# A change to a kernel

A Trainium2 kernel in raw Bass. Each change is traced through the code before it is run; then its result is given, and at the end why.

## The inputs

From the reference program:

~~~python
D_MODEL = 1024
BATCH = 1
SEQ = 256
DEPTH = 2
CTX_LEN = 256
GRID_W = 64
EPS = 1e-6
MLA_HEADS = 4
MLA_Q_RANK = 256
MLA_KV_RANK = 128
MLA_NOPE = 64
MLA_ROPE = 32
MLA_V = 64
ROPE_BASE = 10000.0
Q_BLOCK = 128
NA_HEADS = 4
NA_DIM = 64
NA_KR = 8
NA_KC = 16
ML_HEADS = 4
ML_QK = 64
ML_V = 128
ML_CHUNK = 128
N_EXPERTS = 16
D_EXPERT = 1024
EC_FACTOR = 2
MLA_W = MLA_HEADS * MLA_V
NA_W = NA_HEADS * NA_DIM
ML_W = ML_HEADS * ML_V
IN_SIZES = (MLA_Q_RANK, MLA_KV_RANK, MLA_ROPE,
            NA_W, NA_W, NA_W,
            ML_HEADS * ML_QK, ML_HEADS * ML_QK, ML_W, ML_W, 4 * ML_HEADS,
            3 * D_MODEL)
D_IN = sum(IN_SIZES)
kernel_name = 'hybrid_mla_natten_mlstm_ecmoe_diffusion'
_drawn_inputs = setup_inputs
def setup_inputs(seed: int = 0) -> dict:
    key = jax.random.key(seed)
    ks = iter(jax.random.split(key, 32))
    nrm = lambda shape, scale: jax.random.normal(next(ks), shape, jnp.float32) * scale
    L, D = DEPTH, D_MODEL
    f_bias = jnp.linspace(3.0, 6.0, ML_HEADS)
    gate_base = jnp.concatenate([jnp.zeros(ML_HEADS), f_bias, jnp.zeros(ML_HEADS), f_bias])
    return {
        'x': nrm((BATCH, SEQ, D), 1.0),
        'c': nrm((BATCH, D), 1.0),
        'ctx': nrm((BATCH, CTX_LEN, D), 1.0),
        'c_ctx': nrm((D,), 1.0),
        'w_mod': nrm((L, D, 6 * D), 0.5 * D ** -0.5),
        'b_mod': nrm((L, 6 * D), 0.02),
        'g_pre1': 1.0 + nrm((L, D), 0.02),
        'g_post1': 1.0 + nrm((L, D), 0.02),
        'g_pre2': 1.0 + nrm((L, D), 0.02),
        'g_post2': 1.0 + nrm((L, D), 0.02),
        'w_in': nrm((L, D, D_IN), D ** -0.5),
        'g_q': 1.0 + nrm((L, MLA_Q_RANK), 0.02),
        'g_kv': 1.0 + nrm((L, MLA_KV_RANK), 0.02),
        'w_uq': nrm((L, MLA_Q_RANK, MLA_HEADS, MLA_NOPE + MLA_ROPE), MLA_Q_RANK ** -0.5),
        'w_ukv': nrm((L, MLA_KV_RANK, MLA_HEADS, MLA_NOPE + MLA_V), MLA_KV_RANK ** -0.5),
        'rpb': nrm((L, NA_HEADS, 2 * NA_KR - 1, 2 * NA_KC - 1), 0.1),
        'b_ml_gates': gate_base + nrm((L, 4 * ML_HEADS), 0.1),
        'g_ml': 1.0 + nrm((L, ML_W), 0.02),
        'w_br_mla': nrm((L, MLA_W, D), MLA_W ** -0.5),
        'w_br_na': nrm((L, NA_W, D), NA_W ** -0.5),
        'w_br_ml': nrm((L, ML_W, D), ML_W ** -0.5),
        'w_out': nrm((L, D, D), D ** -0.5),
        'w_router': nrm((L, D, N_EXPERTS), D ** -0.5),
        'w_e1': nrm((L, N_EXPERTS, D, D_EXPERT), D ** -0.5),
        'w_e3': nrm((L, N_EXPERTS, D, D_EXPERT), D ** -0.5),
        'w_e2': nrm((L, N_EXPERTS, D_EXPERT, D), D_EXPERT ** -0.5),
    }
def setup_inputs(seed=0):
    import zlib
    import numpy as np
    out = dict(_drawn_inputs(seed))
    spreads = {}
    factors = {'g_post2': 3.091, 'g_q': 7.716, 'g_kv': 2.715, 'rpb': 5.281}
    for name, (base, spread) in spreads.items():
        noise = np.random.default_rng([zlib.crc32(name.encode()), seed]).standard_normal(out[name].shape)
        drawn = base * np.exp(spread * noise) if base else spread * noise
        out[name] = jnp.asarray(drawn.astype(out[name].dtype))
    for name, factor in factors.items():
        out[name] = (out[name] * factor).astype(out[name].dtype)
    return out
~~~

## The kernel

This version passes the check below. Parts that the changes do not touch are left out, as marked.

~~~python
from contextlib import ExitStack
import numpy as np
import concourse.bass as bass
from concourse import mybir
F32 = mybir.dt.float32
ALU = mybir.AluOpType
ACT = mybir.ActivationFunctionType
AX = mybir.AxisListType
P = 128
D = 1024
KD = D // P
CTX = 256
SEQ = 256
T = CTX + SEQ
EPS = 1e-6
NEG = -1e30
GRID_W = 64
HEADS = 4
# ... lines 19 to 21 left out
QK = NOPE + ROPE
NA_KR, NA_KC = 8, 16
RPB_R, RPB_C = 2 * NA_KR - 1, 2 * NA_KC - 1
ML_V = 128
N_EXP = 16
CAP = 32
GROUP = P // CAP
# ... lines 29 to 33 left out
MOD_GROUPS = [(l, g) for l in range(2) for g in range(3)]
# ... lines 35 to 46 left out
        self.streams = [0, 1] if n == 0 else [1]
        self.chunks = [2 * s + c for s in self.streams for c in range(2)]
# ... lines 49 to 51 left out
        self.ns = len(self.streams)
# ... lines 53 to 57 left out
        self.NW = D // self.NT
UNITS0, PAIRS0 = 32, 8
LAYER0 = dict(
    params_mg=16, params=64, wgp_ready=1, wuqr_ready=1, v_ones=1, rel_loaded=16 * 2 * HEADS, rel_mm=1, rel_turned=1, rel_ready=1,
    n1_rstd=4, n1_xn=4, n1_tr=KD, n1_lat=KD, n1_ctx=KD, n2_rstd=4, router_scaled=1, shift_ready=1, xt_lo=4, xt_hi=4, xt_act=4, xt_dve=4,
# ... lines 63 to 66 left out
    attn_v=UNITS0 // 2, attn_o=UNITS0 // 2, mg_gate=18, mg_sig=24, mg_branch=24, mg_used=24, merged=KD,
    wo_ready=16, wo_taken=16, g1_ready=4, g1_taken=4, g2_ready=4, g2_taken=4, post1_rstd=4, post2_rstd=4,
# ... lines 69 to 84 stand in the diff
            loads += [("mod", *MOD_GROUPS[1], k) for k in ks]
    loads += [("in", layer, C_CKV, C_NQ - C_CKV)]
    loads += [("in", layer, c, BLK) for c in (C_CQ, C_MO, C_MO + BLK)]
# ... lines 88 to 100 left out
def ring_loads(layer):
    return [w for w in weight_loads(layer) if w[0] != "branch"]
# ... lines 103 to 123 left out
GROUPS = N_EXP // GROUP
EXPERT_LOADS = []
# ... lines 126 to 130 left out
BASE = []
# ... lines 132 to 138 left out
SPARE_ORDER = [[8, 9, 10, 11, 12], [13, 14, 15], [8, 9, 10, 11], [12, 13, 14, 16], [17, 18, 15, 19]]
# ... lines 140 to 154 left out
def issue_order(l):
    order = [(w, None) for w in weight_loads(l)]
    experts = [(("expert", l, *a), j) for j, a in enumerate(EXPERT_LOADS)]
    def pick(js):
        return [experts[j] for j in js]
    if l == 0:
# ... lines 161 to 167 stand in the diff
def backbone(nc, x, c, ctx, c_ctx, w_mod, b_mod, g_pre1, g_post1, g_pre2, g_post2, w_in, g_q, g_kv, w_uq, w_ukv,
             rpb, b_ml_gates, g_ml, w_br_mla, w_br_na, w_br_ml, w_out, w_router, w_e1, w_e3, w_e2, rope, out):
    with ExitStack() as stack:
# ... lines 171 to 173 left out
        def sem(name):
            if name not in sems:
                sems[name] = stack.enter_context(nc.semaphore(name))
            return sems[name]
        layers = [Layer(0), Layer(1)]
        X = sb("X", 4, D)
# ... lines 180 to 184 left out
        ident = sb("ident", P)
# ... lines 186 to 204 left out
        pick = sb("pick", 2, 32)
        eps_t = sb("eps_t", 1)
        stat = sb("stat", 64)
# ... lines 208 to 210 left out
        def view(at, *dims):
            n = int(np.prod(dims))
            assert at + n <= ARENA, (at, dims)
            v = arena[:, at:at + n]
            if len(dims) == 1:
                return v
            names = "abcde"[:len(dims)]
            return v.rearrange(f"p ({' '.join(names)}) -> p {' '.join(names)}",
                               **{k: d for k, d in zip(names, dims)})
        hT = view(0, KD, T)
# ... lines 221 to 231 left out
        E = [view(14352 + 2048 * b, 4, T) for b in range(2)]
# ... lines 233 to 237 left out
        xn1 = view(12304, 4, D)
        junk1 = view(19968, D)
# ... lines 240 to 261 left out
        Ym = view(14336, 4, D)
        G1 = view(18432, 2, D)
        tmp1 = view(20480, D)
        junk_y = view(12288, D)
# ... lines 266 to 270 left out
        Yg = view(12288, 2, D)
# ... lines 272 to 279 stand in the diff
        lgT = view(22400, T)
        wk = [view(22400 + 256 * b, SEQ) for b in range(2)]
        GT = view(22400, 2, SEQ)
# ... lines 283 to 289 left out
        ps = stack.enter_context(nc.psum_tensor("ps", [P, 8, 512], F32))
        COL_C, COL_GQ, COL_GKV, COL_GML = 0, 16, 20, 22
        def mod_col(l, vec, k, s):
            return modT[:, l, vec // 2, k % 4, 2 * (vec % 2) + k // 4, s:s + 1]
        SH1, SC1, GT1, SH2, SC2, GT2 = range(6)
# ... lines 295 to 304 left out
        used = sem("weights_used")
# ... lines 306 to 308 left out
        def _(sp):
# ... lines 310 to 312 left out
            sp.dma_start(vrow[20:22, :], g_kv).then_inc(small, 16)
            sp.dma_start(vrow[22:30, :], g_ml.rearrange("l (k p) -> (l k) p", p=P)).then_inc(small, 16)
            sp.dma_start(rope_t[64:96, :, :], rope).then_inc(small, 16)
            for s, src in ((1, x), (0, ctx)):
                sp.dma_start(X[:, 2 * s:2 * s + 2, :], src.rearrange("a (c p) d -> p (a c) d", p=P)).then_inc(sem("x_loaded"), 16)
            def spare_free(l, name):
                if name[:3] == "mix" and name[3:].isdigit():
                    sp.wait_ge(sem("mg_branch"), before("mg_branch", l) + 24)
# ... lines 321 to 327 stand in the diff
                elif name == "old_rows":
                    sp.wait_ge(sem("mod_tr"), 6)
                elif name == "ya0":
                    if l:
                        sp.wait_ge(sem("mg_branch"), before("mg_branch", l) + 18)
                    else:
                        sp.wait_ge(sem("x_post1"), 2)
# ... lines 335 to 387 left out
                sp.wait_ge(sem("x_post2"), before("x_post2", 1) + s + 1)
# ... lines 389 to 391 left out
        def _(pool):
            done = [0]
            def own(ins):
                done[0] += 1
                ins.then_inc(sem("pool_own"), 1)
                pool.wait_ge(sem("pool_own"), done[0])
# ... lines 398 to 412 left out
                    pool.wait_ge(sem("mod_row"), o)
# ... lines 414 to 478 left out
            def gates_weights(l):
                if l:
                    pool.wait_ge(sem("x_post2"), 4)
                pool.wait_ge(sem("params_mg"), before("params_mg", l) + 16)
                own(pool.memset(gate_sum[:, :, :, :], 0.0))
                for d in range(2):
                    for f in range(2):
                        at = (2 * d + f) * HEADS
                        own(pool.tensor_copy(gate_sum[:, f, d, 0:HEADS], sum4[:, at:at + HEADS]))
                pool.nop().then_inc(sem("wgp_ready"), 1)
            def rope_weights(l):
                pool.wait_ge(sem("params"), before("params", l) + 64)
                for k in range(2):
                    q, r = (wuq[:, k, :, at:at + ROPE].rearrange("p h (a b i) -> p h a b i", a=2, b=2) for at in (NOPE, QK))
                    for b in range(2):
# ... lines 494 to 500 stand in the diff
                pool.wait_ge(sem("sc_ready"), before("sc_ready", l) + HEADS)
                for r in range(2):
                    for h in range(HEADS):
                        at = ((l * HEADS + h) * RPB_R + NA_KR - 1 - 2 - r) * RPB_C + NA_KC - GRID_W
                        src = bass.AP(rpb.tensor, at, [[1, GRID_W], [RPB_C, 6], [1, GRID_W]])
                        pool.dma_start(BT[64 * r:64 * r + 64, h, :, :], src).then_inc(sem("rel_loaded"), 16)
                pool.wait_ge(sem("rel_turned"), before("rel_turned", l) + 1)
                half = NA_KC // 2
# ... lines 509 to 535 left out
                pool.wait_ge(sem("mod_col"), 6 if l else 3)
# ... lines 537 to 567 left out
                        pool.memset(Ya[:, 4 - L.nt:4, :], 0.0).then_inc(sem("ya_added"), 1)
# ... lines 569 to 574 left out
        def _(pe):
# ... lines 576 to 581 left out
            def transpose(o, i, n):
                return pe.transpose(o, i, ident[0:n, 0:n])
            def mod_product(o, k):
                w = next_slot()
                for j in range(4):
                    mm = pe.matmul(ps[32 * j:32 * j + 32, 6, :], cT[:, k, :], w[:, 512 * j:512 * j + 512],
                                   start=k == 0, stop=k == KD - 1, skip_group_check=True)
                mm.then_inc(used, 1)
# ... lines 590 to 595 left out
                return len(mods)
# ... lines 597 to 611 stand in the diff
                        mod_turn(o)
            def mod_turn(o):
                l, g = MOD_GROUPS[o]
                src = mod_tmp[:, :] if g == 0 else gate_row(l, g)
                pe.wait_ge(sem("mod_row"), o + 1)
                if o:
                    pe.wait_ge(sem("mod_col"), o)
                for b in range(4):
# ... lines 620 to 639 stand in the diff
                    if k >= 2:
# ... lines 641 to 644 left out
                    mm.then_inc(sem("n1_tr"), 1)
# ... lines 646 to 674 left out
            for l, L in enumerate(layers):
                tq = L.tq
                if l == 0:
# ... lines 678 to 681 left out
                    for k in range(KD // 2):
                        mod_product(0, k)
                    first_turn()
                    for k in range(KD // 2, KD):
# ... lines 686 to 696 stand in the diff
                    assert i == pj[0]
                    pj[0] += 1
# ... lines 699 to 705 stand in the diff
                        mm = pe.matmul(ps[32 * b:32 * b + 32, PROJECTION_BANK[i], :], stationary(k), hT[:, k, :],
                                       start=k < 4, stop=k >= 4, skip_group_check=True)
# ... lines 708 to 812 left out
                    pe.wait_ge(sem("mod_row"), 2)
# ... lines 814 to 912 left out
                for jp in range(KD // 2):
                    wb = branches[jp % 2]
                    pe.wait_ge(sem(f"branch_landed_{jp % 2}"), 48 * (2 * l + jp // 2 + 1))
                    for m in range(3):
                        if jp:
                            wg = blk(next_slot())
                        for half in range(2):
# ... lines 920 to 927 left out
                            k0, src = ((0, aT["mla"]), (2, aT["na"]), (4, mT))[m]
                            nk_ = 4 if m == 2 else 2
                            freed = 0
                            for k in range(nk_):
                                if k == nk_ - 2 and half:
                                    freed = (1 if jp else 0) + mods_done(l, u)
                                mm = pe.matmul(ps[:, 3 + u % 3, tq], wb[:, k0 + k, cols], src[:, k, tq],
                                               start=k == 0, stop=k == nk_ - 1)
# ... lines 936 to 943 stand in the diff
                    for si, s in enumerate(L.streams):
                        for half in range(2):
                            g = si * 2 + half
# ... lines 947 to 949 left out
                            pe.matmul(ps[:, gate_bank(which, g), :], ident[:, r:r + 1].to_broadcast([P, P]), row,
                                      start=True, stop=True).then_inc(sem(f"g{which}_ready"), 1)
# ... lines 952 to 968 left out
                        pe.wait_ge(sem("mod_col"), 6 if l else 4)
# ... lines 970 to 1016 left out
                    pe.wait_ge(sem("mod_row"), 4)
# ... lines 1018 to 1030 left out
                M, NT, NW = L.M, L.NT, L.NW
# ... lines 1032 to 1035 left out
                        pe.wait_ge(sem("ya_added"), before("ya_added", l) + 1 + NB_ * (g - 1))
# ... lines 1037 to 1039 left out
                                pe.wait_ge(sem("mod_row"), 5)
# ... lines 1041 to 1049 left out
                        pe.wait_ge(sem("g2_taken"), before("g2_taken", l) + 2 * L.ns)
# ... lines 1051 to 1059 left out
                def scatter(g):
                    pe.wait_ge(sem("y_taken"), before("y_taken", l) + (g + 1) * GROUP)
                    pe.wait_ge(sem("gt_ready"), before("gt_ready", l) + g + 1)
                    pe.wait_ge(sem("ya_added"), before("ya_added", l) + 1 + NB_ * g)
                    for o in range(NB_):
                        si, c2, half = o // 4, (o // 2) % 2, o % 2
                        if o >= 4:
# ... lines 1067 to 1072 stand in the diff
                            x_at = 2 * (e // GROUP) + q // 2 + 1
                            pe.wait_ge(sem("xs_lat"), before("xs_lat", l) + x_at)
                            if L.ns == 2:
# ... lines 1076 to 1087 left out
                        mm.then_inc(used, 1)
                def turn_units(e):
                    pe.wait_ge(sem("hid_ready"), before("hid_ready", l) + e + 1)
                    for b in range(nb):
# ... lines 1092 to 1098 stand in the diff
                        w = next_slot().rearrange("p (k n) -> p k n", k=2)
# ... lines 1100 to 1107 left out
                for e in range(N_EXP + 1):
# ... lines 1109 to 1114 left out
                        pe.wait_ge(sem("ya_added"), before("ya_added", l) + 1 + NB_ * (GROUPS - 1))
                        spread_gate(2)
                    if at == 1 and g:
                        if l == 0 and g == 1:
                            pe.wait_ge(sem("mod_col"), 5)
# ... lines 1120 to 1122 left out
                    if at == 3:
                        turn_gates(g)
                        if l == 0 and g == 0:
# ... lines 1126 to 1136 stand in the diff
            def own(ins):
                done[0] += 1
                ins.then_inc(sem("act_own"), 1)
                act.wait_ge(sem("act_own"), done[0])
            def copy(o, i):
                return act.activation(o, i, ACT.Copy)
            def rstd(o, i, n):
                own(act.activation(o, i, ACT.Ln, bias=eps_t[:, 0:1], scale=1.0 / n))
                return act.activation(o, o, ACT.Exp, scale=-0.5)
            def exp_ln():
                act.preload_act_table_set("natural_log_exp_and_others")
            def mod_cols(o):
                l, g = MOD_GROUPS[o]
                act.wait_ge(sem("mod_tr"), o + 1)
                src = ps[:, 7, :].rearrange("p (b j r) -> p b j r", b=4, r=32)[:, :, :, 0:2]
                copy(modT[:, l, g, :, :, :], src).then_inc(sem("mod_col"), 1)
# ... lines 1153 to 1165 stand in the diff
                assert i == pj[0]
                pj[0] += 1
                act.wait_ge(sem("proj_ready"), i + 1)
                return ps[:, PROJECTION_BANK[i], :]
            def took(ins):
                ins.then_inc(sem("proj_taken"), 1)
# ... lines 1172 to 1178 left out
            for s, at in ((1, 0), (0, 8)):
                ins = copy(cT[:, :, s:s + 1], vcol[:, at:at + 8].rearrange("p (k a) -> p k a", a=1))
            ins.then_inc(sem("vcol_ready"), 1)
            exp_ln()
            for l, L in enumerate(layers):
# ... lines 1184 to 1194 stand in the diff
                    mod_cols(0)
                    act.wait_ge(sem("mod_col"), 1)
                    act.wait_ge(sem("raw_ctx"), KD)
                    for k in range(KD):
                        v = hT[:, k, 0:CTX]
# ... lines 1200 to 1207 stand in the diff
                b = bank(l, "gate_rows")
                for p0, row in ((0, rI), (64, rF)):
                    act.activation(row[p0:p0 + 32, :], b[p0:p0 + 32, :], ACT.Identity, bias=bml[p0:p0 + 32, l:l + 1])
                    ins = act.activation(row[p0 + 32:p0 + 64, :].rearrange("p (s t) -> p s t", s=2)[:, :, ::-1],
                                         b[p0 + 32:p0 + 64, :].rearrange("p (s t) -> p s t", s=2), ACT.Identity,
                                         bias=bml[p0 + 32:p0 + 64, l:l + 1])
# ... lines 1214 to 1242 left out
                act.wait_ge(sem("act_own"), done[0])
# ... lines 1244 to 1289 left out
                for i in range(nu + 1):
                    if i < nu:
# ... lines 1292 to 1295 left out
                        act.activation(Pa[i % 2][:, 0:n_], ps[:, i % 2, 0:n_], ACT.Exp, bias=stat[:, 32 + i % 2:33 + i % 2],
                                       accum_out=stat[:, 34 + i % 2:35 + i % 2]).then_inc(sem("attn_exp"), 1)
# ... lines 1298 to 1304 left out
                for u in range(24):
                    if u >= 3:
                        act.wait_ge(sem("mg_used"), before("mg_used", l) + u - 2)
                    if u >= 6:
# ... lines 1309 to 1324 stand in the diff
                    for nb in range(4):
# ... lines 1326 to 1329 left out
                        copy(Ym[:, t, nb * BLK:(nb + 1) * BLK], ps[:, o % 6, 0:BLK]).then_inc(sem("wo_taken"), 1)
                        o += 1
                    if j == 0:
                        if l == 0:
# ... lines 1334 to 1340 stand in the diff
                        .then_inc(sem("xt_act"), 1)
                def parts_taken(j):
                    cols = slice(L.chunks[j] * P, (L.chunks[j] + 1) * P)
                    act.wait_ge(sem("logit_parts"), before("logit_parts", l) + j + 1)
                    copy(lgT[:, cols], ps[:, 2, cols]).then_inc(sem("lgT_ready"), 1)
# ... lines 1346 to 1388 left out
                for e in range(N_EXP + 1):
                    if e < N_EXP:
                        act.wait_ge(used, expert_load(l, e, 0, 3) + 1)
                        if e:
                            act.wait_ge(sem("hid_ready"), before("hid_ready", l) + e)
                        act.activation(sghs[l][:, 0:NW], ps[:, 0, 0:NW], ACT.Silu).then_inc(sem("silu"), 1)
# ... lines 1395 to 1400 stand in the diff
                    if at == 1 and g + 1 < GROUPS:
                        scale_rows(g + 1)
                    if at == 2 and g + 1 < GROUPS and L.ns == 2:
                        gathered_ctx(g + 1)
                    if at == 3:
                        act.wait_ge(sem("gt_tr"), before("gt_tr", l) + g + 1)
                        copy(GT[:, 0:L.ns, :], ps[:, 4, 0:256 * L.ns].rearrange("p (s t) -> p s t", s=L.ns))\
                            .then_inc(sem("gt_ready"), 1)
# ... lines 1409 to 1417 stand in the diff
            def own(ins):
                done[0] += 1
                ins.then_inc(sem("dve_own"), 1)
                dve.wait_ge(sem("dve_own"), done[0])
# ... lines 1422 to 1428 stand in the diff
                dve.wait_ge(sem("mod_rows_ready"), o + 1)
                own(dve.tensor_tensor(dst, ps[:, 6, :], b_row[:, :], ALU.add))
# ... lines 1431 to 1437 stand in the diff
                if done_:
# ... lines 1439 to 1445 stand in the diff
                    else:
                        ins = dve.tensor_scalar(acc[s], w_slot(n), cT[:, k, s:s + 1], None, ALU.mult)
                ins.then_inc(sem("mod_part"), 1)
            def mod4_part(k):
                s_ = f"mix{k % 4}"
                w = spare_slots[s_]
                dve.wait_ge(sem(f"weights_landed_{s_}"), 16 * (k // 4 + 1))
                dve.wait_ge(sem("mod_part"), 3 * KD + k)
                for j in range(4):
                    cols = slice(512 * j, 512 * j + 512)
                    if k:
                        ins = dve.scalar_tensor_tensor(out=mod4_acc[j], in0=w[:, cols], scalar=cT[:, k, 1:2], in1=mod4_acc[j],
                                                       op0=ALU.mult, op1=ALU.add)
# ... lines 1459 to 1484 stand in the diff
                    mod_row(0)
                    dve.wait_ge(sem("mod_col"), 1)
                    dve.wait_ge(sem("raw_lat"), KD)
                    for k in range(KD):
# ... lines 1489 to 1497 stand in the diff
                dve.wait_ge(sem("proj_taken"), pj_index(l, "gate_rows") + 1)
                fg = slice(64, 128)
                dve.scalar_tensor_tensor(out=rA[fg, :], in0=rF[fg, :], scalar=-1.0, in1=rF[fg, :],
                                         op0=ALU.mult, op1=ALU.max).then_inc(sem("abs_f"), 1)
# ... lines 1502 to 1647 left out
                for u in range(24):
# ... lines 1649 to 1654 left out
                    else:
# ... lines 1656 to 1658 left out
                        ins = dve.tensor_tensor(dst, dst, tmp_m[:, tq], ALU.add)
                        if m == 2:
                            ins.then_inc(sem("merged"), 1)
# ... lines 1662 to 1669 stand in the diff
                    mod_row(3)
                def post(which, j, t, Y, G, tmp):
                    s = t // 2
                    if t % 2 == 0:
                        dve.wait_ge(sem(f"g{which}_taken"), before(f"g{which}_taken", l) + 2 * L.streams.index(s) + 2)
                    dve.wait_ge(sem(f"post{which}_rstd"), before(f"post{which}_rstd", l) + j + 1)
                    own(dve.scalar_tensor_tensor(out=tmp, in0=Y[:, t, :], scalar=stat[:, 40 + t:41 + t], in1=G[:, s, :],
                                                 op0=ALU.mult, op1=ALU.mult))
                    dve.tensor_tensor(X[:, t, :], X[:, t, :], tmp, ALU.add).then_inc(sem(f"x_post{which}"), 1)
                    dve.wait_ge(sem(f"x_post{which}"), before(f"x_post{which}", l) + j + 1)
                ns = L.ns
# ... lines 1681 to 1760 left out
                def scatter_add(g):
                    for o in range(NB_):
                        si, c2, half = o // 4, (o // 2) % 2, o % 2
                        y = Ya[:, 2 * L.streams[si] + c2, half * 512:(half + 1) * 512]
                        dve.wait_ge(sem("scattered"), before("scattered", l) + g * NB_ + (o + 1))
                        dve.tensor_tensor(y, y, ps[:, 4 + o % 4, :], ALU.add).then_inc(sem("ya_added"), 1)
                gathered_lat(0)
                for e in range(N_EXP + 1):
# ... lines 1769 to 1775 left out
                    if e < N_EXP:
                        dve.wait_ge(sem("silu"), before("silu", l) + e + 1)
                        dve.wait_ge(used, expert_load(l, e, 1, 3) + 1)
                        dve.tensor_tensor(hids[l][:, 0:NW], sghs[l][:, 0:NW], ps[:, 1, 0:NW], ALU.mult)\
                            .then_inc(sem("hid_ready"), 1)
# ... lines 1781 to 1800 stand in the diff
    return 6 + g % 2 if which == 1 else 4 + g
# ... lines 1802 to 1815 left out
def y_piece(L, j):
    return (j % 2, (j // 2) * L.NW) if L.ns == 2 else (0, j * L.NW)
# ... lines 1818 to 1838 left out
~~~

## The check

Each version is built for the chip and then run in the instruction-level simulator with its race detector on. The run must end, and the outputs must be finite and agree with the reference within bounds. A version can fail by a data race, a semaphore race, a deadlock, NaN or inf, wrong values, a read of memory that it has not written, or a refusal by the build. The simulator fills memory that was never written with NaN and refuses most reads of bytes that still belong to an earlier tile.

## Change 1, to the kernel above

~~~diff
--- before.py
+++ after.py
@@ -69,16 +69,16 @@
     x_post1=4, x_post2=4, logit_parts=4, lgT_ready=4, logits=4, logits_used=4, lg_shift=1, lg_exp=1, aff_ready=1, affT_tr=1, rank_ready=1, rank_tr=1,
     hot_ready=16, rows_scaled=16, weighted=4, gathered=16, gt_tr=4, gt_ready=4, xs_lat=8, xs_ctx=8, silu=N_EXP,
     hid_ready=N_EXP, hid_tr=N_EXP, hidT_ready=N_EXP, y_taken=N_EXP,
-    scattered=32, ya_added=33,
+    scattered=32, ya_added=25, ya_kept=1,
 )
 def before(name, l):
     return LAYER0[name] * l
-SUMMED = {2: 6, 3: 15}
+SUMMED = [{2: 6, 3: 15}, {5: 6}]
 FIRST_SUMMED = [(0, 1), (2,), (3,), (4, 5), (6, 7), (), ()]
 def mods_summed(l, u):
-    return [(o, u - first) for o, first in SUMMED.items() if l == 0 and first <= u < first + KD]
+    return [(o, u - first) for o, first in SUMMED[l].items() if first <= u < first + KD]
 def weight_loads(layer):
-    loads = [("mod", *MOD_GROUPS[5 if layer else 0], k) for k in range(KD)]
+    loads = [("mod", *MOD_GROUPS[0], k) for k in range(KD)] if layer == 0 else []
     for c, ks in zip((C_MQ, C_MK, C_MV, C_MV + BLK, C_NQ, C_NK, C_NV), FIRST_SUMMED):
         loads.append(("in", layer, c, BLK))
         if layer == 0:
@@ -161,7 +161,7 @@
         mods = [(("mod4", l, k), None) for k in range(KD)]
         order += mods[:4] + experts[:4] + mods[4:] + pick(SPARE_ORDER[0]) + experts[4:8] + pick(SPARE_ORDER[1]) + experts[16:]
         return order
-    return order[:-4] + pick(SPARE_ORDER[2][:3]) + order[-4:] + pick(SPARE_ORDER[2][3:]) + experts[:4] + pick(SPARE_ORDER[3]) + \
+    return order[:-4] + pick(SPARE_ORDER[2][:2]) + order[-4:] + pick(SPARE_ORDER[2][2:]) + experts[:4] + pick(SPARE_ORDER[3]) + \
         experts[4:8] + pick(SPARE_ORDER[4]) + experts[20:]
 def expert_load(l, e, m, q):
     return BASE[l] + len(ring_loads(l)) + EXPERT_LOADS.index((e, m, q))
@@ -272,8 +272,8 @@
         Ya = view(14336, 4, D)
         sghs, hids, hidTs = ([view(18432 + 512 * b, 512), view(18432 + 256 * b, 256)] for b in range(3))
         G2s = [view(8192, 2, D), view(7168, 2, D)]
-        tmp2s = [view(10240, D), view(9216, D)]
         junk2 = view(18432, D)
+        diag = view(19456, 4, P)
         aff = view(22016, 4, N_EXP)
         lg = view(22080, 4, N_EXP)
         affT = view(22144, SEQ)
@@ -321,7 +321,7 @@
                     if l == 0:
                         sp.wait_ge(sem("mod_part"), 3 * KD + 4 + int(name[3:]) + 1)
                 elif name == "ctx_rows":
-                    sp.wait_ge(sem("n1_xn"), before("n1_xn", l) + 4)
+                    sp.wait_ge(sem("h1_tr"), 2 * 2)
                 elif name == "mixer_consts":
                     sp.wait_ge(sem("roped"), before("roped", l) + 1)
                     sp.wait_ge(sem("proj_ready"), pj_index(l, "v3") + 1)
@@ -494,7 +494,10 @@
                         own(pool.tensor_copy(r[:, :, :, b, :], q[:, :, :, 1 - b, :]))
                 pool.nop().then_inc(sem("wuqr_ready"), 1)
             def v_ones(l):
-                pool.wait_ge(sem("n1_tr"), before("n1_tr", l) + KD)
+                if l:
+                    pool.wait_ge(sem("x_post2"), 4)
+                else:
+                    pool.wait_ge(sem("n1_tr"), KD)
                 pool.memset(mv1[:, :, :, ML_V:ML_V + 1], 1.0).then_inc(sem("v_ones"), 1)
                 pool.wait_ge(sem("v_ones"), before("v_ones", l) + 1)
             def rel_bias(l):
@@ -597,15 +600,16 @@
             def mod_sum(o, acc):
                 pe.wait_ge(sem("mod_part"), KD * o)
                 pe.wait_ge(sem("mod_row"), o)
-                for s in range(2):
+                streams = mod_streams(o)
+                for s in streams:
                     for j in range(4):
                         mm = pe.matmul(ps[32 * j:32 * j + 32, 6, :], pick[:, s, :], acc[s][:, 512 * j:512 * j + 512],
-                                       start=s == 0, stop=s == 1, skip_group_check=True)
+                                       start=s == streams[0], stop=s == 1, skip_group_check=True)
                 mm.then_inc(sem("mod_summed"), 1)
-            def merge_mods(u):
-                if u == 7:
+            def merge_mods(l, u):
+                if l == 0 and u == 7:
                     mod_turn(1)
-                for o, first in SUMMED.items():
+                for o, first in SUMMED[l].items():
                     if u == first + KD:
                         mod_sum(o, mod_acc)
                     if u == first + KD + 2:
@@ -620,20 +624,6 @@
                     cols = slice(128 * b, 128 * b + 128) if g == 0 else paired(b)
                     mm = transpose(ps[:, 7, 128 * b:128 * b + 128], src[:, cols], P)
                 mm.then_inc(sem("mod_tr"), 1)
-            def norm_turn(l, which, src, chunks):
-                n = f"n{which}"
-                pe.wait_ge(sem(f"{n}_xn"), before(f"{n}_xn", l) + len(chunks))
-                for k in range(KD):
-                    if k >= 2:
-                        pe.wait_ge(sem(f"{n}_lat"), before(f"{n}_lat", l) + k - 1)
-                        if 0 in chunks:
-                            pe.wait_ge(sem(f"{n}_ctx"), before(f"{n}_ctx", l) + k - 1)
-                    for t in chunks:
-                        mm = transpose(ps[:, 2 * (t // 2) + k % 2, (t % 2) * P:(t % 2 + 1) * P], src[:, t, k * P:(k + 1) * P], P)
-                    mm.then_inc(sem(f"{n}_tr"), 1)
-                pe.wait_ge(sem(f"{n}_lat"), before(f"{n}_lat", l) + KD)
-                if 0 in chunks:
-                    pe.wait_ge(sem(f"{n}_ctx"), before(f"{n}_ctx", l) + KD)
             def first_turn():
                 pe.wait_ge(sem("n1_xn"), 4)
                 for k in range(KD):
@@ -686,11 +676,15 @@
                         mod_product(0, k)
                     mod_turn(0)
                 else:
-                    for k in range(KD):
-                        mod_product(5, k)
-                if l:
-                    norm_turn(l, 1, xn1, range(4))
-                    mod_turn(5)
+                    for t in range(4):
+                        pe.wait_ge(sem("diag_ready"), t + 1)
+                        for k in range(KD):
+                            mm = pe.matmul(ps[:, post_bank(t) + k // 4, k % 4 * P:(k % 4 + 1) * P], X[:, t, k * P:(k + 1) * P],
+                                           diag[:, t, :], start=True, stop=True)
+                            if k % 4 == 3:
+                                mm.then_inc(sem("h1_tr"), 1)
+                    pe.wait_ge(sem("h1_act"), 3)
+                    pe.wait_ge(sem("h1_dve"), 5)
                 pe.wait_ge(sem("wgp_ready"), before("wgp_ready", l) + 1)
                 def parts_of(name, stationary, ready):
                     i = pj_index(l, name)
@@ -699,7 +693,7 @@
                     if BANK_USED_BY[i] is not None:
                         pe.wait_ge(sem("proj_taken"), BANK_USED_BY[i] + 1)
                     for k in range(KD):
-                        if ready:
+                        if ready and l == 0:
                             pe.wait_ge(sem("n1_lat"), before("n1_lat", l) + k + 1)
                             pe.wait_ge(sem("n1_ctx"), before("n1_ctx", l) + k + 1)
                         b = k % 4
@@ -936,8 +930,7 @@
                                 if freed and k == nk_ - 2:
                                     mm.then_inc(used, freed)
                             mm.then_inc(sem("mg_branch"), 1)
-                            if l == 0:
-                                merge_mods(u)
+                            merge_mods(l, u)
                             u += 1
                 def spread_gate(which):
                     row = gate_row(l, which)
@@ -1067,6 +1060,21 @@
                             pe.wait_ge(sem("ya_added"), before("ya_added", l) + NB_ * g + (o - 4 + 2))
                         pe.matmul(ps[:, 4 + o % 4, :], GT[:, si, c2 * P:(c2 + 1) * P], Yg[:, si, half * 512:(half + 1) * 512],
                                   start=True, stop=True).then_inc(sem("scattered"), 1)
+                def sums_into_banks(os):
+                    for o in os:
+                        si, c2, half = o // 4, (o // 2) % 2, o % 2
+                        mm = pe.matmul(ps[:, final_bank(L, o), :], ident[:, :],
+                                       Ya[:, 2 * L.streams[si] + c2, half * 512:(half + 1) * 512],
+                                       start=True, stop=False, skip_group_check=True)
+                def last_scatter():
+                    pe.wait_ge(sem("y_taken"), before("y_taken", l) + N_EXP)
+                    pe.wait_ge(sem("y_half"), l + 1)
+                    for o in range(NB_):
+                        si, c2, half = o // 4, (o // 2) % 2, o % 2
+                        if o == 7:
+                            sums_into_banks((7,))
+                        pe.matmul(ps[:, final_bank(L, o), :], GT[:, si, c2 * P:(c2 + 1) * P], Yg[:, si, half * 512:(half + 1) * 512],
+                                  start=False, stop=True, skip_group_check=True).then_inc(sem("scattered"), 1)
                 def expert_in(e, m):
                     for q in range(4):
                         if e % GROUP == 0 and m == 0:
@@ -1092,7 +1100,11 @@
                         mm = transpose(ps[:, 2, b * P:(b + 1) * P], hids[l][:, paired(b)], P)
                     mm.then_inc(sem("hid_tr"), 1)
                 def expert_out(e):
+                    if e == N_EXP - 1 and L.ns == 2:
+                        sums_into_banks((4, 5))
                     pe.wait_ge(sem("hidT_ready"), before("hidT_ready", l) + e + 1)
+                    if e == N_EXP - 1 and L.ns == 2:
+                        sums_into_banks((6,))
                     if e:
                         pe.wait_ge(sem("y_taken"), before("y_taken", l) + e)
                     for q in range(4):
@@ -1126,11 +1138,14 @@
                             mod_turn(4)
                     if e < N_EXP:
                         expert_in(e, 1)
+                    if e == N_EXP - 1:
+                        pe.wait_ge(sem("gt_ready"), before("gt_ready", l) + GROUPS)
+                        pe.wait_ge(sem("g2_taken"), before("g2_taken", l) + 2 * L.ns)
+                        pe.wait_ge(sem("ya_added"), before("ya_added", l) + 1 + NB_ * (GROUPS - 1))
+                        sums_into_banks(range(4))
                     if e:
                         expert_out(e - 1)
-                scatter(GROUPS - 1)
-                if l == 0:
-                    pe.wait_ge(sem("ya_added"), 8 * GROUPS + 1)
+                last_scatter()
         @block.scalar
         def _(act):
             done = [0]
@@ -1153,13 +1168,14 @@
             def norm_stat(which, t, junk):
                 own(act.activation(junk, X[:, t, :], ACT.Square, accum_out=stat[:, t:t + 1]))
                 rstd(stat[:, t:t + 1], stat[:, t:t + 1], D).then_inc(sem(f"n{which}_rstd"), 1)
-            def norm_ctx(l, which, dst):
-                n = f"n{which}"
-                sc, sh = ((SC1, SH1), (SC2, SH2))[which - 1]
-                for k in range(KD):
-                    act.wait_ge(sem(f"{n}_tr"), before(f"{n}_tr", l) + k + 1)
-                    act.activation(dst[:, k, 0:CTX], ps[:, k % 2, 0:CTX], ACT.Identity, bias=mod_col(l, sh, k, 0),
-                                   scale=mod_col(l, sc, k, 0)).then_inc(sem(f"{n}_ctx"), 1)
+            def h1_bank(t, b):
+                act.wait_ge(sem("h1_tr"), 2 * t + b + 1)
+                s_ = t // 2
+                for i in range(4):
+                    k = 4 * b + i
+                    ins = act.activation(hT[:, k, t * P:(t + 1) * P], ps[:, post_bank(t) + b, i * P:(i + 1) * P], ACT.Identity,
+                                         bias=mod_col(1, SH1, k, s_), scale=mod_col(1, SC1, k, s_))
+                ins.then_inc(sem("h1_act"), 1)
             pj = [0]
             def bank(l, name):
                 i = pj_index(l, name)
@@ -1184,11 +1200,8 @@
                 tq, nt = L.tq, L.nt
                 if l == 0:
                     act.wait_ge(sem("x_loaded"), 32)
-                for t in range(4):
-                    if l:
-                        act.wait_ge(sem("x_post2"), t + 1)
-                    norm_stat(1, t, junk1)
-                if l == 0:
+                    for t in range(4):
+                        norm_stat(1, t, junk1)
                     for k in range(KD):
                         act.wait_ge(sem("n1_tr"), k + 1)
                         copy(hT[:, k, 0:CTX], ps[:, k % 2, 0:CTX]).then_inc(sem("raw_ctx"), 1)
@@ -1200,8 +1213,8 @@
                         act.activation(v, v, ACT.Identity, bias=mod_col(0, SH1, k, 0), scale=mod_col(0, SC1, k, 0))\
                             .then_inc(sem("n1_ctx"), 1)
                 else:
-                    norm_ctx(l, 1, hT)
-                    mod_cols(5)
+                    for t in range(1, 4):
+                        h1_bank(t, 1)
                 took_plain(gate_parts, bank(l, "gate_parts"))
                 took_plain(mq[:, 0, tq], bank(l, "mq0")[:, tq])
                 act.wait_ge(sem("bml_loaded"), 128)
@@ -1309,16 +1322,18 @@
                         act.wait_ge(sem("mg_gate"), before("mg_gate", l) + u - 5)
                     src = early[u] if u < 6 else ps[:, u % 3, :]
                     act.activation(sg_m[u % 3][:, tq], src[:, tq], ACT.Sigmoid).then_inc(sem("mg_sig"), 1)
-                    if l == 0 and u in (8, 17):
-                        mod_cols(1 if u == 8 else 2)
+                    if l == 0 and u == 8:
+                        mod_cols(1)
+                    if u == 17:
+                        mod_cols(5 if l else 2)
                 exp_ln()
                 def gate_rows_taken(which, G):
                     for si, s in enumerate(L.streams):
                         for half in range(2):
                             act.wait_ge(sem(f"g{which}_ready"), before(f"g{which}_ready", l) + 2 * si + half + 1)
                             copy(G[:, s, 512 * half:512 * half + 512], ps[:, gate_bank(which, 2 * si + half), :]).then_inc(sem(f"g{which}_taken"), 1)
-                def post_stat(which, t, Y, junk):
-                    own(act.activation(junk, Y[:, t, :], ACT.Square, accum_out=stat[:, 40 + t:41 + t]))
+                def post_stat(which, t, y, junk):
+                    own(act.activation(junk, y, ACT.Square, accum_out=stat[:, 40 + t:41 + t]))
                     rstd(stat[:, 40 + t:41 + t], stat[:, 40 + t:41 + t], D).then_inc(sem(f"post{which}_rstd"), 1)
                 o = 0
                 for j, t in enumerate(L.chunks):
@@ -1334,7 +1349,7 @@
                             mod_cols(3)
                         gate_rows_taken(1, G1)
                     act.wait_ge(sem("wo_taken"), before("wo_taken", l) + o)
-                    post_stat(1, t, Ym, junk_y)
+                    post_stat(1, t, Ym[:, t, :], junk_y)
                 def rows_turned(j):
                     act.wait_ge(sem("xt_lo"), before("xt_lo", l) + j + 1)
                     copy(XTs[l][:, L.chunks[j], 0:4, :], ps[:, 4 * (j % 2), :].rearrange("p (k t) -> p k t", k=4))\
@@ -1395,6 +1410,12 @@
                     if e:
                         act.wait_ge(sem("hid_tr"), before("hid_tr", l) + e)
                         copy(hidTs[l][:, 0:NW], ps[:, 2, 0:NW]).then_inc(sem("hidT_ready"), 1)
+                    if e == N_EXP:
+                        act.wait_ge(used, expert_load(l, N_EXP - 1, 2, 3) + 1)
+                        for j in range(2, 4):
+                            si, at = y_piece(L, j)
+                            ins = copy(Yg[3 * CAP:4 * CAP, si, at:at + NW], ps[j * CAP:(j + 1) * CAP, 3, 0:NW])
+                        ins.then_inc(sem("y_half"), 1)
                     g, at = divmod(e, GROUP)
                     if e == N_EXP - 2:
                         gate_rows_taken(2, G2s[l])
@@ -1409,9 +1430,25 @@
                         if l == 0 and g == 0:
                             mod_cols(4)
                 exp_ln()
-                for j, t in enumerate(L.chunks):
-                    act.wait_ge(sem("ya_added"), before("ya_added", l) + 4 * L.ns * (GROUPS - 1) + 2 * (j + 1) + 1)
-                    post_stat(2, t, Ya, junk2)
+                def post_last(j):
+                    act.wait_ge(sem("scattered"), before("scattered", l) + 4 * L.ns * (GROUPS - 1) + 2 * (j + 1))
+                    b = final_bank(L, 2 * j)
+                    post_stat(2, L.chunks[j], ps[:, b:b + 2, :].rearrange("p b n -> p (b n)"), junk2)
+                def stat_next(t):
+                    act.wait_ge(sem("x_post2"), t + 1)
+                    norm_stat(1, t, junk1)
+                if l == 0:
+                    post_last(0)
+                    post_last(1)
+                    stat_next(0)
+                    post_last(2)
+                    stat_next(1)
+                    post_last(3)
+                    stat_next(2)
+                    stat_next(3)
+                else:
+                    post_last(0)
+                    post_last(1)
         @block.vector
         def _(dve):
             done = [0]
@@ -1422,7 +1459,7 @@
             def mod_row(o):
                 l, g = MOD_GROUPS[o]
                 dst = mod_tmp[:, :] if g == 0 else gate_row(l, g)
-                if 1 <= o <= 4:
+                if o:
                     dve.wait_ge(sem("mod_summed"), o)
                 else:
                     dve.wait_ge(used, mod_loaded(o))
@@ -1431,7 +1468,8 @@
                 dve.scalar_tensor_tensor(out=dst, in0=dst, scalar=one_add[:, g:g + 1], in1=g_row[:, :],
                                          op0=ALU.add, op1=ALU.mult).then_inc(sem("mod_row"), 1)
             def mod_part(o, k):
-                n = ring_loads(0).index(("mod", *MOD_GROUPS[o], k))
+                lw = 1 if o == 5 else 0
+                n = BASE[lw] + ring_loads(lw).index(("mod", *MOD_GROUPS[o], k))
                 done_ = KD * (o - 1) + k
                 acc = first_acc if o == 1 else mod_acc
                 dve.wait_ge(landed(n), 16 * USE[n])
@@ -1439,7 +1477,7 @@
                     dve.wait_ge(sem("mod_part"), done_)
                 if k == 0 and o > 1:
                     dve.wait_ge(sem("mod_summed"), o - 1)
-                for s in range(2):
+                for s in mod_streams(o):
                     if k:
                         ins = dve.scalar_tensor_tensor(out=acc[s], in0=w_slot(n), scalar=cT[:, k, s:s + 1], in1=acc[s],
                                                        op0=ALU.mult, op1=ALU.add)
@@ -1459,26 +1497,26 @@
                     else:
                         ins = dve.tensor_scalar(mod4_acc[j], w[:, cols], cT[:, k, 1:2], None, ALU.mult)
                 ins.then_inc(sem("mod_part"), 1)
-            def norm_rows(l, which, j, t, dst):
-                n = f"n{which}"
-                dve.wait_ge(sem(f"{n}_rstd"), before(f"{n}_rstd", l) + j + 1)
-                a, b = dst[:, t, :], X[:, t, :]
-                if which == 2:
-                    a, b = a.rearrange("p (q k i) -> p q k i", q=4, k=2), b.rearrange("p (q i k) -> p q k i", q=4, k=2)
-                dve.tensor_scalar(a, b, stat[:, t:t + 1], None, ALU.mult).then_inc(sem(f"{n}_xn"), 1)
-            def norm_lat(l, which, hdst):
-                n = f"n{which}"
-                sc, sh = ((SC1, SH1), (SC2, SH2))[which - 1]
-                for k in range(KD):
-                    dve.wait_ge(sem(f"{n}_tr"), before(f"{n}_tr", l) + k + 1)
-                    dve.tensor_scalar(hdst[:, k, CTX:T], ps[:, 2 + k % 2, 0:SEQ], mod_col(l, sc, k, 1), mod_col(l, sh, k, 1),
-                                      ALU.mult, ALU.add).then_inc(sem(f"{n}_lat"), 1)
+            def norm_rows(t):
+                dve.wait_ge(sem("n1_rstd"), t + 1)
+                dve.tensor_scalar(xn1[:, t, :], X[:, t, :], stat[:, t:t + 1], None, ALU.mult).then_inc(sem("n1_xn"), 1)
+            def diagonal(t):
+                dve.wait_ge(sem("n1_rstd"), before("n1_rstd", 1) + t + 1)
+                dve.tensor_scalar(diag[:, t, :], ident[:, :], stat[:, t:t + 1], None, ALU.mult).then_inc(sem("diag_ready"), 1)
+            def h1_bank(t, b):
+                dve.wait_ge(sem("h1_tr"), 2 * t + b + 1)
+                s_ = t // 2
+                for i in range(4):
+                    k = 4 * b + i
+                    ins = dve.tensor_scalar(hT[:, k, t * P:(t + 1) * P], ps[:, post_bank(t) + b, i * P:(i + 1) * P],
+                                            mod_col(1, SC1, k, s_), mod_col(1, SH1, k, s_), ALU.mult, ALU.add)
+                ins.then_inc(sem("h1_dve"), 1)
             dve.wait_ge(sem("consts_ready"), 1)
             for l, L in enumerate(layers):
                 tq, nt = L.tq, L.nt
-                for t in range(4):
-                    norm_rows(l, 1, t, t, xn1)
                 if l == 0:
+                    for t in range(4):
+                        norm_rows(t)
                     for k in range(KD):
                         dve.wait_ge(sem("n1_tr"), k + 1)
                         dve.tensor_copy(hT[:, k, CTX:T], ps[:, 2 + k % 2, 0:SEQ]).then_inc(sem("raw_lat"), 1)
@@ -1489,9 +1527,6 @@
                         v = hT[:, k, CTX:T]
                         dve.tensor_scalar(v, v, mod_col(0, SC1, k, 1), mod_col(0, SH1, k, 1), ALU.mult, ALU.add)\
                             .then_inc(sem("n1_lat"), 1)
-                else:
-                    mod_row(5)
-                    norm_lat(l, 1, hT)
                 if l == 0:
                     for k in FIRST_SUMMED[0]:
                         mod_part(1, k)
@@ -1662,8 +1697,8 @@
                             dve.wait_ge(sem("merged"), before("merged", l) + 2 * jp + half + 1)
                         else:
                             own(ins)
-                    if l == 0 and u == 15:
-                        mod_row(2)
+                    if u == 15:
+                        mod_row(5 if l else 2)
                     for o, k in mods_summed(l, u):
                         mod_part(o, k)
                 if l == 0:
@@ -1781,20 +1816,49 @@
                     if e:
                         ee = (e - 1) % GROUP
                         dve.wait_ge(used, expert_load(l, e - 1, 2, 3) + 1)
-                        for j in range(4):
+                        for j in range(4 if e < N_EXP else 2):
                             si, at = y_piece(L, j)
                             ins = dve.tensor_copy(Yg[ee * CAP:(ee + 1) * CAP, si, at:at + NW],
                                                   ps[j * CAP:(j + 1) * CAP, 3, 0:NW])
                         ins.then_inc(sem("y_taken"), 1)
-                scatter_add(GROUPS - 1)
-                dve.wait_ge(sem("ya_added"), before("ya_added", l) + NB_ * GROUPS + 1)
-                for j, t in enumerate(L.chunks):
-                    post(2, j, t, Ya, G2s[l], tmp2s[l])
+                def scaled(j):
+                    t = L.chunks[j]
+                    if j % 2 == 0:
+                        dve.wait_ge(sem("g2_taken"), before("g2_taken", l) + j + 2)
+                    dve.wait_ge(sem("scattered"), before("scattered", l) + NB_ * (GROUPS - 1) + 2 * (j + 1))
+                    b = final_bank(L, 2 * j)
+                    own(dve.tensor_tensor(Ya[:, t, :], ps[:, b:b + 2, :].rearrange("p b n -> p (b n)"), G2s[l][:, t // 2, :], ALU.mult))
+                def residual(j):
+                    t = L.chunks[j]
+                    dve.wait_ge(sem("post2_rstd"), before("post2_rstd", l) + j + 1)
+                    dve.scalar_tensor_tensor(out=X[:, t, :], in0=Ya[:, t, :], scalar=stat[:, 40 + t:41 + t], in1=X[:, t, :],
+                                             op0=ALU.mult, op1=ALU.add).then_inc(sem("x_post2"), 1)
+                for j in range(2):
+                    scaled(j)
+                    residual(j)
                 if l == 0:
-                    dve.wait_ge(sem("x_post2"), 4)
+                    diagonal(0)
+                    scaled(2)
+                    residual(2)
+                    scaled(3)
+                    diagonal(1)
+                    h1_bank(0, 0)
+                    residual(3)
+                    diagonal(2)
+                    h1_bank(0, 1)
+                    h1_bank(1, 0)
+                    diagonal(3)
+                    h1_bank(2, 0)
+                    h1_bank(3, 0)
 def mod_loaded(o):
-    l = 1 if o == 5 else 0
-    return BASE[l] + ring_loads(l).index(("mod", *MOD_GROUPS[o], KD - 1)) + 1
+    return ring_loads(0).index(("mod", *MOD_GROUPS[o], KD - 1)) + 1
+def mod_streams(o):
+    return (1,) if o == 5 else (0, 1)
+def post_bank(t):
+    return (4, 6, 0, 2)[t]
+def final_bank(L, o):
+    si, c2, half = o // 4, (o // 2) % 2, o % 2
+    return (post_bank(2 * si + c2) if L.ns == 2 else 4 + 2 * c2) + half
 def gate_step(f, nu):
     return next(i for i in range(nu) if (f + 1) * KD <= 6 * KD * (i + 1) // nu)
 def gate_bank(which, g):
~~~

### Trace

1. Hunks, in the diff's order.
 - The table sets `ya_added=25, ya_kept=1`. `SUMMED` becomes per layer, and mod group 5 moves from the start of layer 1 into its merge.
 - The layer-1 issue order takes two spares, not three, before the last four loads.
 - `tmp2s` goes; `diag` appears at 19456..19968.
 - `ctx_rows` waits `h1_tr` 4. `v_ones` in layer 1 waits `x_post2` 4.
 - `mod_sum` uses `mod_streams`; `merge_mods` takes `l`.
 - `norm_turn`, `norm_ctx` and `norm_lat` go. Layer 1 multiplies X by a diagonal into `post_bank(t)`, drained by `h1_bank` on ACT and DVE.
 - The last scatter accumulates Ya plus the scatter in PSUM, in `final_bank`.
 - ACT copies half of the last Yg (`y_half`).
 - `post_last`, `scaled` and `residual` replace the old tail.

2. Counts for `ya_added`: one memset, then `scatter_add` for g=0,1,2 with NB_=8 gives 1+24=25, the new constant. Layer 1 reaches 25+1+12. `scattered` stays 4*8=32, since `last_scatter` still posts eight. `ya_kept` has no printed user.

3. Does mod group 5 count correctly? In layer 1 `mod_part(5,k)` waits 32+k. Groups 1, 2 and 3 and the mod4 parts gave 32. At k=0 it waits `mod_summed` 4; at k=7 it makes `mod_part` 40, which `mod_sum(5)` needs. Parts run at u=6..13, the PE sum comes at u=14, `mod_row(5)` at u=15, the turn at u=16 (`mod_row` 6, `mod_col` 5), and `mod_cols(5)` at u=17. That is group 2's schedule in layer 0. With only stream 1, `start=s == streams[0]` is true for s=1, so bank 6 is opened and row 0 becomes zero. The new `n` uses `BASE[1]`. The middle of `weight_loads` and the place of `mod_acc` are left out.

4. Can `old_rows`, waiting `mod_tr` 6, block SP now that 6 comes at u=16? The spares come after `order[:-4]`, which holds everything but the last four loads. Whether those four include anything the merge needs lies in left-out lines. `mod_col` 6 at PE and Pool mirrors 4 and 3 in layer 0.

5. Sums into banks, layer 0. At e=15 PE waits `gt_ready` 4, `g2_taken` 4 and `ya_added` 25, then writes banks 4..7. ACT reaches `gt_ready` 4 at its e=15 after `silu`, `hid_tr` 15 and `gt_tr`. None of those needs `expert_out(14)`, so no cycle forms if `turn_units(14)` precedes; that call line is left out. Banks 4..7 held gates and GT, both drained by the waits.

6. Banks 0 and 1 (o=4,5) are opened in `expert_out(15)`. `turn_units(15)` waited `hid_ready` 16, which follows the ACT read of bank 0 and the DVE read of bank 1. Bank 2 (o=6) opens after `hidT_ready` 16. Bank 3 (o=7) opens after `y_taken` 16 and `y_half` 1. The opening matmul covers the full 128x512 bank, so the bits are set and `start=False` adds. Layer 1 uses only 4..7, and `y_half` reaches 2.

7. Last Yg: DVE copies j=0,1 from partitions 0..63 of bank 3, ACT copies j=2,3 from 64..127. The quadrants differ, which the Trainium skill's PSUM page gives as clean. Destinations are columns 0..511 against 512..1023 in layer 0, and 0..511 against 512..1023 of stream 0 in layer 1. No overlap.

8. Tail: `scaled(0)` waits `scattered` 24+2 and reads banks 4,5. `post_last(0)` on ACT waits the same 26 and reads the same banks. Is that a conflict? Both only read, and no semaphore orders them. The PSUM page says that a ScalarE read beside a VectorE read of one bank and quadrant raises a collision on silicon. No bytes are altered, so it is no race over data; whether the simulator's detector counts two reads is not shown. This stays the open risk. Operands are legal: one PSUM input and one SBUF input, contiguous over two banks.

9. `scaled` overwrites Ya[t] after PE read it through `ident`, an earlier matmul than the counted `scattered`. `own` orders it before `residual`. `residual` posts `x_post2`; ACT's `stat_next(t)` waits t+1.

10. Order of the tail. ACT: post 0, post 1, stat 0, post 2, stat 1, post 3, stat 2, stat 3. DVE: `diagonal(0)` needs `n1_rstd` 5 (stat 0), then `residual(2)` needs post 2, `diagonal(1)` needs stat 1, `h1_bank(0,0)` needs `h1_tr` 1, `residual(3)` needs post 3. PE needs only `diag_ready` 1 for t=0, so each wait is met. Later, `h1_bank(1,0)` needs `diag_ready` 2, already given; `h1_bank(3,0)` follows `diagonal(3)`.

11. PE writes bank `post_bank(t)` after `diag_ready`, behind `n1_rstd`, behind `x_post2`. Thus both readers of that bank have finished. DVE drains five banks and ACT three: `h1_dve` 5, `h1_act` 3, eight in all. No bank is shared there. PE then projects only after both, so removing the per-k waits under `l == 0` is covered.

12. Buffers. `diag` covers `hidTs[0]` at 19456, last read by `expert_out(15)`, ahead of `scattered` 26. `junk2` ends at 19456 and `junk1` starts at 19968, both clear of `diag`. hT at 0..4096 misses `G2s[0]` at 8192. Shift and scale come from group 3, drained in layer 0. `ctx_rows` at `h1_tr` 4 means PE finished X tiles 0 and 1, with the ACT and DVE uses before it.

13. `v_ones` at `x_post2` 4: Yg and Ya are then dead and xn1 is not written in layer 1. It could still meet `junk1` or `diag`; the place of `mv1` is left out.

14. Weighing: counts, banks and the order of the waits close. The riskiest access is the paired ACT and DVE read of step 8, harmless to values since both are reads behind `scattered`; a detector that flags such pairs would give B. The forecast is a pass, with that reservation.

Verdict before the run: it passes the check (chance of passing: 66 in 100).

### Result

The version failed with a data race.

~~~text
PsumBankConflict: PSUM bank conflict (core 0): Activation READ(ps) and the earlier DVE READ(ps) both use PSUM bank 4, partitions 0-31, and nothing orders them: the earlier instruction is DVE instruction #628 and engine Activation is only synchronized with DVE instructions through #627.
Prior Instruction I-10157 : DVE TensorTensor wait:S[scattered]>=26 out=[dt.float32@arena_set+14336:[[23568, 128], [1, 1024]]] in=[dt.float32@ps_set+2048:[[4096, 128], [1, 1024]], dt.float32@arena_set+8192:[[23568, 128], [1, 1024]]] op=AluOpType.mult  update:S[dve_own]++1
Current Instruction I-8317 : ACT Activation wait:S[scattered]>=26 out=[dt.float32@arena_set+18432:[[23568, 128], [1, 1024]], dt.float32@stat_set+40:[[64, 128], [1, 1]]] in=[dt.float32@ps_set+2048:[[4096, 128], [1, 1024]], 0, 1, 0] func=ActivationFunctionType.Square  update:S[act_own]++1
~~~

## Trying a fix

Step 8: DVE #628 is `scaled(0)` reading banks 4 and 5, and the Activation is the Square of `post_last(0)`; both wait `scattered` 26. A repair can order each pair; `post2_rstd`, already posted after each Square, serves in `scaled` for every j and both layers.

~~~diff
--- before.py
+++ after.py
@@ -1828,4 +1828,5 @@
                     dve.wait_ge(sem("scattered"), before("scattered", l) + NB_ * (GROUPS - 1) + 2 * (j + 1))
                     b = final_bank(L, 2 * j)
+                    dve.wait_ge(sem("post2_rstd"), before("post2_rstd", l) + j + 1)
                     own(dve.tensor_tensor(Ya[:, t, :], ps[:, b:b + 2, :].rearrange("p b n -> p (b n)"), G2s[l][:, t // 2, :], ALU.mult))
                 def residual(j):
~~~

Each Square completes before `post2_rstd` rises, so `scaled(j)` now reads after it. No cycle forms: ACT needs `x_post2` 1 before post 2 and 2 before post 3, and `residual(0)` and `residual(1)` give both first. Counts and space stay the same. The remaining risk is a later fault in layer 1, in `mv1`, the moved group 5 loads or left-out waits, none of which the run had shown; a pass is more likely than not. Chance of passing: 77 in 100.

The patched version passed the check.

The run confirms that the new wait orders each pair of reads, and that the rest of the change passes the check; the patched version was not run on a chip. The patch cures the fault in both layers. It makes `scaled` wait for the Ln and Exp of `rstd` as well as for the Square, although only the Square reads the bank. The same wait in `residual` is now redundant.

## Why change 1 failed

The rule is on the Trainium skill's PSUM page: two different engines on one bank and quadrant at once collide, a ScalarE read against a VectorE read included. A shared producer count orders neither reader against the other. If the reads overlap on a chip (not run), the error is raised and colliding readers mostly get wrong data. Before the change both places read `Ya` in SBUF, and `post` waited `post2_rstd` first.

The trace in hindsight. Step 8 went wrong in its weighing. It found the exact pair, banks and shared threshold, and noted that "no semaphore orders them", then wrote "No bytes are altered, so it is no race over data". It treated a PSUM collision as a question of changed bytes, but the page it cited measures a hardware error and wrong data for colliding readers, which was reason enough to count the pair as a fault. Step 14 repeated the error with "harmless to values since both are reads".

The printed code was enough: in `scaled` nothing waited on ACT's Square. Step 7 had applied the bank and quadrant rule properly to the split copy out of bank 3, where the partitions differ; the same test on banks 4 and 5, with all 128 partitions on both sides, fails. Steps 2, 11 and 12 hold in their counts for `ya_added`, `h1_act` and `h1_dve`, and in the place of `diag` over `hidTs[0]`.

To carry over. When a change lets two different engines access PSUM, check that semaphores order the two accesses, directly or through other instructions, wherever they share a bank and a 32-partition quadrant; this holds for reads and writes alike, read against read included, and waiting on the same producer count does not order them.
